# Two-layer hybrid trunk: RWKV, LRU, retention and SSD mixers with FFN

A Trainium2 kernel in Tile, and a series of changes to it. Each change is traced through the code, then its result is given.

The kernel runs `DEPTH` = 2 layers over `T` = 528 tokens, kept as features on partitions and projected in two halves of 264 tokens. `Stream` loads weight units by DMA and splits them into high and low parts, and `big` accumulates three matmuls per slice in a PSUM bank. Inside `layer`, recurrent mixers such as `rwkv_core`, `ssd_core` and `ret_core` walk four chunks of 128 tokens and a tail of 16, carrying a state tile from chunk to chunk. PSUM is shared by three pools: `psb` and `psr` with three slots each and `psm` with two. The scheduler derives the waits for tile data from tile accesses; a tile gets its slot at its first write and gives it back after its last access.

## The inputs

The reference program's inputs, by name, type and shape:

~~~text
x: float32 [1, 512, 1024]
meta_tokens: float32 [16, 1024]
pre_mix_norm: float32 [2, 1024]
post_mix_norm: float32 [2, 1024]
pre_ffn_norm: float32 [2, 1024]
post_ffn_norm: float32 [2, 1024]
w_in: float32 [2, 1024, 3332]
w_out: float32 [2, 1024, 1024]
ssd_conv_w: float32 [2, 4, 768]
ssd_conv_b: float32 [2, 768]
ssd_dt_bias: float32 [2, 4]
ssd_a_log: float32 [2, 4]
ssd_d: float32 [2, 4]
ssd_norm_w: float32 [2, 256]
rwkv_mu: float32 [2, 1024]
rwkv_w0: float32 [2, 256]
rwkv_w2: float32 [2, 64, 256]
rwkv_a0: float32 [2, 256]
rwkv_a2: float32 [2, 64, 256]
rwkv_g2: float32 [2, 128, 256]
rwkv_k_k: float32 [2, 256]
rwkv_k_a: float32 [2, 256]
rwkv_r_k: float32 [2, 4, 64]
rwkv_ln_w: float32 [2, 256]
rwkv_ln_b: float32 [2, 256]
lru_conv_w: float32 [2, 4, 256]
lru_conv_b: float32 [2, 256]
lru_wa: float32 [2, 4, 64, 64]
lru_ba: float32 [2, 256]
lru_wx: float32 [2, 4, 64, 64]
lru_bx: float32 [2, 256]
lru_lambda: float32 [2, 256]
ret_gn_w: float32 [2, 256]
ffn_w_gate: float32 [2, 1024, 2816]
ffn_w_up: float32 [2, 1024, 2816]
ffn_w_down: float32 [2, 2816, 1024]
~~~

## The kernel

This version passes the check below. Parts that the changes do not touch are left out, as marked.

~~~python
from collections import deque
from contextlib import ExitStack
import numpy as np
import concourse.bass as bass
import concourse.tile as tile
from concourse import mybir
from concourse._compat import with_exitstack
F32 = mybir.dt.float32
F32R = mybir.dt.float32r
I32 = mybir.dt.int32
AF = mybir.ActivationFunctionType
ALU = mybir.AluOpType
AX = mybir.AxisListType
PSUM = bass.MemoryType.PSUM
D = 1024
KD = 8
T = 528
NMETA = 16
DEPTH = 2
FT = 22
HALF = ((0, 264), (264, 264))
CHUNKS = ((0, 128), (128, 128), (256, 128), (384, 128), (512, 16))
NORM_EPS = 1e-6
RWKV_GN_EPS = 64e-5
RET_GN_EPS = 1e-5
UW = 540
_RW, _LR, _RE = 1028, 2052, 2564
IN_TILES = {
# ... lines 29 to 35 left out
IN_ORDER = list(IN_TILES)
NU_IN = len(IN_ORDER)
UNITS = NU_IN + 8 + 2 * FT + FT
Y_ORDER = ["rwkv0", "rwkv1", "lru0", "lru1", "ret0", "ret1", "ssd0", "ssd1"]
COLS = {}
NCOL = 0
# ... lines 42 to 50 left out
def constants():
# ... lines 52 to 62 left out
    for b in (8, 16, 32):
        m = (row[:, None] // (2 * b) == c[None, :] // b) & (row[:, None] % (2 * b) >= b)
        out[f"lev{b}"] = m.astype(np.float64)
    out["bm8"] = (row[:, None] // 8 == np.arange(64)[None, :] // 8).astype(np.float64)
    out["id8"] = (row[:, None] % 8 == np.arange(8)[None, :]).astype(np.float64)
    out["tri"] = (p[:, None] <= p[None, :]).astype(np.float64)
    out["trirev"] = (p[:, None] > p[None, :]).astype(np.float64)
    out["negm"] = np.where(p[:, None] <= p[None, :], 0.0, -1e30)
    reset = np.ones((128, T))
    reset[:, ::64] = 0.0
    lg = np.log1p(-np.exp2(-5.0 - np.arange(4)))
    sc = 32.0 ** -0.5
    rel = p[None, :] - p[:, None]
    dec = np.where(rel[:, None, :] >= 0, np.exp(np.maximum(rel, 0)[:, None, :] * lg[None, :, None]), 0.0) * sc
    out["decT"] = dec.reshape(128, 512)
    hd = p // 32
    out["qdec"] = np.exp((p[None, :] + 1) * lg[hd][:, None])
    out["kdec"] = np.exp((127 - p)[:, None] * lg[hd][None, :]) * sc
    out["rblk"] = (hd[:, None] == (np.arange(256) // 64)[None, :]).astype(np.float64)
    out["hmask"] = (hd[:, None] == np.arange(4)[None, :]).astype(np.float64)
    out["gC"] = np.exp(128 * lg[hd])[:, None]
    half = 16
    freqs = (np.float32(10000.0) ** (-np.arange(half, dtype=np.float32) / np.float32(half))).astype(np.float32)
    ang = (np.arange(T, dtype=np.float32)[None, :] * freqs[p % 16][:, None]).astype(np.float32).astype(np.float64)
    rope = np.stack([np.cos(ang), np.sin(ang) * np.where(p % 32 < 16, -1.0, 1.0)[:, None], reset], axis=1)
    off, n = {}, 0
# ... lines 89 to 92 left out
CONST, COFF, ROPE = constants()
@with_exitstack
def trunk(ctx, tc, hT, wstream, wdt, cols, lora, lruw, const, rope, out, dbg=None):
    nc = tc.nc
    V, S, G, PE = nc.vector, nc.scalar, nc.gpsimd, nc.tensor
    dbg = dbg or {}
    cpool = ctx.enter_context(tc.tile_pool(name="cpool", bufs=1))
    wraw = ctx.enter_context(tc.tile_pool(name="wraw", bufs=3))
    whl = ctx.enter_context(tc.tile_pool(name="whl", bufs=3))
    ap = ctx.enter_context(tc.tile_pool(name="ap", bufs=16))
    up = ctx.enter_context(tc.tile_pool(name="up", bufs=NU_SLOTS))
    small = ctx.enter_context(tc.tile_pool(name="small", bufs=2))
    dram = ctx.enter_context(tc.tile_pool(name="dram", bufs=1, space=bass.MemoryType.DRAM))
    psb = ctx.enter_context(tc.tile_pool(name="psb", bufs=3, space=PSUM))
    psr = ctx.enter_context(tc.tile_pool(name="psr", bufs=3, space=PSUM))
    psm = ctx.enter_context(tc.tile_pool(name="psm", bufs=2, space=PSUM))
    ident = cpool.tile([128, 128], F32, name="ident")
    cst = cpool.tile([128, CONST.shape[1] - 128], F32, name="cst")
    def C(name, a=0, b=None):
        o, w = COFF[name]
        return cst[:, o - 128 + a : o - 128 + (w if b is None else b)]
    blk64 = C("blk64")
    id64 = cpool.tile([128, 64], F32, name="id64")
    ones = cpool.tile([128, 128], F32, name="ones")
    V.memset(ones, 1.0)
    eps_c = cpool.tile([128, 1], F32, name="eps_c")
    V.memset(eps_c, NORM_EPS)
    uid = [0]
    def nm(s):
        uid[0] += 1
        return f"{s}_{uid[0]}"
    def mx(shape=(128, 512)):
        return psm.tile(list(shape), F32, tag="mx", name=nm("mx"))
    def mxr(shape=(128, 512)):
        return psr.tile(list(shape), F32, tag="r", name=nm("mr"))
    def U(name, dt=F32, w=T):
        t = up.tile([128, UW], dt, tag="u", name=nm(name))
        return t[:, :w]
    def stt(eng, out, in0, scalar, in1, op0, op1):
        eng.scalar_tensor_tensor(out=out, in0=in0, scalar=scalar, in1=in1, op0=op0, op1=op1)
    def tt(eng, out, in0, in1, op):
        eng.tensor_tensor(out=out, in0=in0, in1=in1, op=op)
    def ts(eng, out, in0, s1, s2, op0, op1):
        eng.tensor_scalar(out=out, in0=in0, scalar1=s1, scalar2=s2, op0=op0, op1=op1)
    def mul(eng, out, a, b):
        tt(eng, out, a, b, ALU.mult)
    def add(eng, out, a, b):
        tt(eng, out, a, b, ALU.add)
    def sub(eng, out, a, b):
        tt(eng, out, a, b, ALU.subtract)
    def behind(after):
        stack = ExitStack()
        for a in after:
            stack.enter_context(tc.issue_after(a.ins))
        return stack
    last_hilo = []
    def hilo(hi, lo, src):
        last_hilo[:] = (S.copy(out=hi, in_=src), V.tensor_tensor(out=lo, in0=src, in1=hi.bitcast(F32), op=ALU.subtract))
    def rsqrt_small(v, n, m):
        r = small.tile([128, 32], F32, tag="rs_r", name=nm("rs_r"))[:n, :m]
        t = small.tile([128, 32], F32, tag="rs_t", name=nm("rs_t"))[:n, :m]
        hm = small.tile([128, 32], F32, tag="rs_h", name=nm("rs_h"))[:n, :m]
# ... lines 155 to 161 left out
    def softplus_small(x, n, m):
        tl = lambda s: small.tile([128, 32], F32, tag="sp_" + s, name=nm("sp"))[:n, :m]
# ... lines 164 to 175 left out
        o = small.tile([128, 32], F32, tag="sp_o", name=nm("sp_o"))[:n, :m]
        stt(V, o, p, 2.0, y, ALU.mult, ALU.add)
        return o
    class Stream:
        LA = 2
        def __init__(self):
            self.raw, self.q, self.extra = {}, deque(), {}
            self.nd = self.ns = self.ng = 0
        def dma(self):
            if self.nd < DEPTH * UNITS:
                r = wraw.tile([128, 1024], F32, tag="raw", name=nm("raw"))
                nc.sync.dma_start(out=r, in_=wstream[self.nd])
                self.raw[self.nd] = r
                self.nd += 1
        def split(self, after=()):
            with behind(after):
                self._split()
        def _split(self):
# ... lines 194 to 200 left out
            hi = pool.tile([128, 8, 128], F32R, tag="whi", name=nm("whi"), bufs=bufs)
            lo = pool.tile([128, 8, 128], F32R, tag="wlo", name=nm("wlo"), bufs=bufs)
# ... lines 203 to 206 left out
        def get(self):
            while self.ns <= self.ng + self.LA and self.ns < DEPTH * UNITS:
                self.split()
            self.ng += 1
            return self.q.popleft()
    W = Stream()
    def rstd_bc(accs, n, keep=None, prior=None):
# ... lines 214 to 219 left out
        if keep is None:
            rc = small.tile([128, 4], F32, tag="rc", name=nm("rc"))[:m, :nch]
# ... lines 222 to 237 left out
    class SumSq:
        def __init__(self, n):
            self.n, self.acc, self.cnt = n, None, 0
        def add(self, srcs):
            sq = pair_tile("sq", self.n)
            if isinstance(srcs, (list, tuple)):
                for a, src in enumerate(srcs):
                    S.activation(out=sq[:, a, :], in_=src, func=AF.Square)
            else:
                self.last = S.activation(out=sq, in_=srcs, func=AF.Square)
            self.merge(sq)
        def merge(self, sq):
            sq = sq.rearrange("p a b -> p (a b)")
            if self.cnt == 0:
                self.acc = sq
            else:
                add(V, self.acc, self.acc, sq)
            self.cnt += 1
        def rstd(self, **kw):
            w = self.acc.shape[1]
            return rstd_bc([self.acc[:, a : a + self.n] for a in range(0, w, self.n)], self.n, **kw)
    def pair(name, n, where=None):
        if where is up:
            t = up.tile([128, UW], F32R, tag="u", name=nm(name))
        else:
            t = (where or ap).tile([128, 528], F32R, tag="act", name=nm(name))
        t = t[:, 0 : 2 * n].rearrange("p (a b) -> p a b", a=2)
        return t[:, 0, :], t[:, 1, :]
    def split_half(name, src, n, pool=None):
        hi, lo = pair(name, n, pool)
        hilo(hi, lo, src)
        return hi, lo
    def norm_half(hs, n, wcol, ss, first=False):
        r = ss.rstd()
        res = []
# ... lines 273 to 280 left out
    def scaled_parts(t, n, wcol, k):
        hi, lo = pair("hn", n)
        S.activation(out=hi, in_=t, func=AF.Copy, scale=wcol[:, k : k + 1])
        stt(V, lo, t, wcol[:, k : k + 1], hi.bitcast(F32), ALU.mult, ALU.subtract)
        return hi, lo
    def pair_tile(name, n):
        return U(name, w=2 * n).rearrange("p (a b) -> p a b", a=2)
    def load_h(src, s, n, engines=(nc.sync,), tile=pair_tile):
        hs = [tile("h", n) for _ in range(KD // 2)]
        for k, t in enumerate(hs):
            engines[k % len(engines)].dma_start(out=t, in_=src[:, 2 * k : 2 * k + 2, s : s + n])
        return hs
    def big(ps, wt, acts, first, last):
        m = len(wt)
        for i, ((whi, wlo), (ahi, alo)) in enumerate(zip(wt, acts)):
            PE.matmul(ps, lhsT=whi, rhs=ahi, start=first and i == 0, stop=False)
            PE.matmul(ps, lhsT=whi, rhs=alo, start=False, stop=False)
            PE.matmul(ps, lhsT=wlo, rhs=ahi, start=False, stop=last and i == m - 1)
    def bank(n, i=0):
        return (psb.tile([128, 512], F32, tag="big", name=nm("pb")) if i == 0 else mxr())[:, :n]
    def product(w, acts, n, i=0):
        ps = bank(n, i)
        big(ps, [(w[0][:, k, :], w[1][:, k, :]) for k in range(KD)], acts, True, True)
        return ps
    colt = []
    def P(l, name, a=0, b=None):
        o, w = COLS[name]
        return colt[l][:, o + a : o + (w if b is None else b)]
    h_first = [load_h(hT, *HALF[0], engines=(nc.sync,))]
    for l in range(DEPTH):
        colt.append(cpool.tile([128, NCOL], F32, name=f"cols{l}"))
    nc.scalar.dma_start(out=colt[0], in_=cols[0])
    W.dma()
    nc.sync.dma_start(out=ident, in_=const[:, 0:128])
    W.dma()
    h_first.append(load_h(hT, *HALF[1], engines=(nc.sync,)))
    W.dma()
    nc.sync.dma_start(out=colt[1], in_=cols[1])
    nc.sync.dma_start(out=cst, in_=const[:, 128:])
    hn = [None, None]
    def first_norm(i):
        ss = SumSq(HALF[i][1])
        for t in h_first[i]:
            ss.add(t)
        if i == 0:
            W.split((ss.last,))
        hn[i] = norm_half(h_first[i], HALF[i][1], P(0, "pre_mix"), ss, i == 0)
    warm = cpool.tile([128, 1], F32, name="warm")
    S.activation(out=warm, in_=eps_c, func=AF.Sqrt)
    first_norm(0)
    with behind(tuple(last_hilo)):
        add(V, id64, ident[:, 0:64], ident[:, 64:128])
    first_hilo = tuple(last_hilo)
    with behind(first_hilo):
        lam_in = cpool.tile([128, 4], F32, name="lam_in")
        for l in range(DEPTH):
            V.tensor_scalar(out=lam_in[:, 2 * l : 2 * l + 2], in0=P(l, "lam"), scalar1=-1.0, scalar2=None, op0=ALU.mult)
        sp8 = cpool.tile([128, 4], F32, name="sp8")
        V.tensor_scalar(out=sp8, in0=softplus_small(lam_in, 128, 4), scalar1=8.0, scalar2=None, op0=ALU.mult)
        nsp8 = cpool.tile([128, 4], F32, name="nsp8")
        V.tensor_scalar(out=nsp8, in0=sp8, scalar1=-1.0, scalar2=None, op0=ALU.mult)
        der = []
        for l in range(DEPTH):
            d = {}
            def tl(name, w):
                return cpool.tile([128, w], F32, name=f"{name}{l}")
# ... lines 347 to 355 left out
    def tok_stats(y, n, var, c, tag):
        sq = small.tile([128, 256], F32, tag=tag, name=nm("gn_sq"), bufs=1)[:n]
        S.activation(out=sq, in_=y, func=AF.Square)
        V.tensor_reduce(out=var[:n, c, :], in_=sq.rearrange("p (h e) -> p h e", h=4), axis=AX.X, op=ALU.add)
    def gn_scale(var, eps):
        f = var.rearrange("p a b -> p (a b)")
        ts(V, f, f, 1.0 / 64, eps, ALU.mult, ALU.add)
        return rsqrt_small(f, 128, 20)
    def layer(l, halves, second, y_out):
# ... lines 365 to 367 left out
        cp = lctx.enter_context(tc.tile_pool(name=f"mix{l}", bufs=1))
        def finish(name, yf):
            k = Y_ORDER.index(name)
            for i, (s, n) in enumerate(halves):
                y_out[i][k] = split_half("y", yf[:, s : s + n], n)
        def proj_half(w, i, evac, b=0):
            s, n = HALF[i]
            evac(product(w, hn[i], n, b), s, n)
        def proj(evac):
            w = W.get()
            for i in range(2):
                proj_half(w, i, evac)
        def copy_to(dst, func=AF.Copy):
            return lambda ps, s, n: S.activation(out=dst[:, s : s + n], in_=ps, func=func)
        spilled, live = {}, {}
        def spill(name, func=AF.Copy):
            t = U("sp_" + name)
            proj(copy_to(t, func))
            dst = dram.tile([128, T], F32, name=nm("spill"))
            nc.sync.dma_start(out=dst, in_=t)
            spilled[name] = dst
        def keep(name, func=AF.Copy):
            live[name] = U(name)
            proj(copy_to(live[name], func))
        def fetch(name):
            if name in live:
                return live[name]
            t = U(name + "f")
            nc.sync.dma_start(out=t, in_=spilled[name])
            return t
        mu_idx = {"r0": 0, "r1": 1, "k0": 2, "k1": 3, "v0": 4, "v1": 5, "lat": 6, "glat": 7}
        rw = {}
        lora_t = cp.tile([128, 512], F32, tag="lora", name=nm("lora"))
        with behind(first_hilo):
            nc.scalar.dma_start(out=lora_t, in_=lora[l])
        edge = cp.tile([128, 8], F32, tag="edge", name=nm("edge"))
# ... lines 404 to 408 left out
            def f(ps, s, n):
                tmp = rw["tmp"]()[:, 0 : n + 1]
                S.activation(out=tmp[:, 1 : n + 1], in_=ps, func=AF.Copy, scale=mu)
                if s == 0:
                    V.memset(tmp[:, 0:1], 0.0)
                    S.copy(out=edge[:, i : i + 1], in_=tmp[:, n : n + 1])
                else:
                    S.copy(out=tmp[:, 0:1], in_=edge[:, i : i + 1])
                stt(V, dst[:, s : s + n], ps, omu, tmp[:, 0:n], ALU.mult, ALU.add)
            return f
        def rwkv_lat():
            S.activation(out=rw["lat"][0:64], in_=rw["lat"][0:64], func=AF.Tanh)
        def rwkv_reset(pp):
            rw["reset"] = pp.tile([128, T], F32, tag="reset", name=nm("reset"), bufs=1)
            nc.scalar.dma_start(out=rw["reset"], in_=rope[:, 2])
        def slots(t, j, i0, i1):
            for c, i in ((0, i0), (1, i1)):
                yield (t[:, j, 0:4, c, i, :],
                       lambda x, c=c: x[:, 0:512].rearrange("p (a b c) -> p a b c", a=4, b=2)[:, :, c, :],
                       lambda x, o, c=c: x[:, 0:520].rearrange("p (a b c) -> p a b c", a=4, b=2)[:, :, c, o : o + 64])
            yield t[:, j, 4, 0, i0, 0:16], lambda x: x[:, 512:528], lambda x, o: x[:, 520 + o : 536 + o]
        def rwkv_decays(pp, js):
            lat = rw["lat"]
            for j in js:
                rw[f"ld{j}"], rw[f"a{j}"] = (pp.tile([128, UW], F32, tag="pre", name=nm(x))[:, :T] for x in ("ld", "a"))
                for s, n in HALF:
                    for rows, dst, b in ((slice(0, 64), rw[f"ld{j}"], "w0"), (slice(64, 128), rw[f"a{j}"], "a0")):
                        ps = mxr()[:, :n]
                        PE.matmul(ps, lhsT=lora_t[rows, 128 * j : 128 * j + 128], rhs=lat[rows, s : s + n], start=True, stop=True)
                        S.activation(out=dst[:, s : s + n], in_=ps, func=AF.Sigmoid, bias=Pl(b, j, j + 1))
        def rwkv_pre(j, pp):
            Up = lambda name, w=T: pp.tile([128, UW], F32, tag="pre", name=nm(name))[:, :w]
# ... lines 441 to 450 left out
            nr = small.tile([128, 12], F32, tag="kk_n", name=nm("kk_n"))[:88]
# ... lines 452 to 481 left out
            for dst, f, e in slots(rw["BK"], j, 0, 1):
                mul(V, dst, f(a), f(c))
            V.tensor_copy(rw["PC"][:, j, :], E1[:, 0:520].rearrange("p (a b) -> p a b", b=65)[:, :, 64])
        def rwkv_bonus(j):
            r, k, v = rw[f"r{j}"], rw[f"k{j}"], rw[f"v{j}"]
            stt(V, r, r, Pl("r_k", j, j + 1), k, ALU.mult, ALU.mult)
            bv_t[j] = cp.tile([128, T], F32, tag="bv", name=nm("bv"), bufs=2)
            for s, n in HALF:
                ps = mxr()[:, :n]
                PE.matmul(ps, lhsT=blk64, rhs=r[:, s : s + n], start=True, stop=True)
                mul(V, bv_t[j][:, s : s + n], ps, v[:, s : s + n])
            S.activation(out=bv_t[j], in_=bv_t[j], func=AF.Identity, bias=Pl("ln_b", j, j + 1))
        def token_major(cp, tag, n=5):
            t = cp.tile([128, n, 256], F32, tag=tag, name=nm("yc"))
            return [t[:, c, :] for c in range(n)]
        def rwkv_core(rp):
            core = lambda name, shape, bufs=1: rp.tile(shape, F32, tag="rc_" + name, name=nm(name), bufs=bufs)
            AR, BK, PC = rw["AR"], rw["BK"], rw["PC"]
            states = [core(f"S{i}", [128, 2, 128]) for i in range(3)]
            for t in states:
                G.memset(t, 0.0)
            var = cp.tile([128, 5, 4], F32, tag="rc_var", name=nm("var"))
            V.memset(var, 1.0)
            yc = token_major(cp, "rc_yc")
            St = None
            h3 = lambda x: x.rearrange("p (h e) -> p h e", e=64)
            Ur = (slice(0, 64), slice(64, 128))
            Vr = (slice(64, 128), slice(0, 64))
            Ac = (slice(64, 128), slice(0, 64))
            Rc = (slice(0, 64), slice(64, 128))
            for p in range(5):
                tail = p == 4
                cs = (0,) if tail else (0, 1)
                nt = 16 if tail else 128
                nu = 64 if tail else 128
                nci = len(cs)
                ur = slice(0, nu)
                pt1, pt2 = mxr(), mxr()
                for c in cs:
                    for j in range(2):
# ... lines 522 to 526 left out
                RZ = core("RZ", [128, 2, 4, 128])
                BT = core("BT", [128, 2, 4, 64])
# ... lines 529 to 531 left out
                GM = []
# ... lines 533 to 596 left out
                for h in range(4):
                    for c in cs:
                        j, hh = divmod(h, 2)
                        PE.matmul(pa[Ur[c], 64 * h : 64 * h + 64], lhsT=GM[hh][Vr[c], j, c, Ac[c]],
                                  rhs=RZ[Vr[c], c, h, 0:64], start=True, stop=True)
                for c in cs:
                    S.copy(out=RZ[Ur[c], c, :, 64:128], in_=h3(pa[Ur[c], 0:256]))
                pw = mxr()
                for h in range(4):
                    for c in cs:
                        PE.matmul(pw[Ur[c], 128 * h : 128 * h + 128], lhsT=Zt[Ur[c], h, :],
                                  rhs=RZ[Ur[c], c, h, :], start=True, stop=True)
                Wt = core("Wt", [128, 4, 64])
                pw4 = pw.rearrange("p (h e) -> p h e", h=4)
                S.copy(out=Wt[ur], in_=pw4[ur, :, 0:64])
                for c in cs:
                    S.copy(out=RZ[Ur[c], c, :, 0:64], in_=pw4[Ur[c], :, 64:128])
                QT = core("QT", [128, 2, 2, 64])
                GT = core("GT", [128, 2, 2, 64])
                pqs = [mxr() for _ in cs]
                for j in range(2):
                    for c in cs:
                        for hh in range(2):
                            PE.matmul(pqs[c][64 * hh : 64 * hh + 64, 64 * j : 64 * j + 64], lhsT=Wt[Ur[c], 2 * j + hh, :],
                                      rhs=GM[hh][Ur[c], j, c, Rc[c]], start=True, stop=True)
                if not tail:
                    for j in range(2):
                        for c in cs:
                            for hh in range(2):
                                PE.matmul(pqs[c][64 * hh : 64 * hh + 64, 128 + 64 * j : 192 + 64 * j],
                                          lhsT=Wt[Ur[c], 2 * j + hh, :], rhs=BT[Ur[c], c, 2 * j + hh, :], start=True, stop=True)
                for c in cs:
                    add(V, QT[:, c], pqs[c][:, 0:128].rearrange("p (j e) -> p j e", j=2), AR[:, :, p, c, 0 if c == 0 else 2, :])
                if not tail:
                    for c in cs:
                        add(V, GT[:, c], pqs[c][:, 128:256].rearrange("p (j e) -> p j e", j=2),
                            id64.unsqueeze(1).to_broadcast([128, 2, 64]))
                py = mxr()
                for j in range(2):
                    for hh in range(2):
                        for c in cs:
                            o = 64 * c
                            PE.matmul(py[o : o + 64, 128 * j + 64 * hh : 128 * j + 64 * hh + 64],
                                      lhsT=GM[hh][:, j, c, Rc[c]], rhs=RZ[:, c, 2 * j + hh, 0:64],
                                      start=j == 0 and hh == 0, stop=St is None and c == 0, skip_group_check=True)
                if not tail:
                    pst = mxr()[:, 0:256].rearrange("p (c j e) -> p c j e", c=2, j=2)
                    for c in cs:
                        for j in range(2):
                            for hh in range(2):
                                PE.matmul(pst[64 * hh : 64 * hh + 64, c, j, :], lhsT=BT[:, c, 2 * j + hh, :],
                                          rhs=RZ[:, c, 2 * j + hh, 0:64], start=c == 0 and j == 0, stop=St is None and c == 0,
                                          skip_group_check=True)
                for c in cs:
                    o = 64 * c
                    if St is not None:
                        for j in range(2):
                            PE.matmul(py[o : o + 64, 128 * j : 128 * j + 128], lhsT=QT[:, c, j, :], rhs=St[:, j, :],
                                      start=False, stop=True, skip_group_check=True)
                    if not tail:
                        Sn = states[(2 * p + c) % 3]
                        hs = [slice(64 * hh, 64 * hh + 64) for hh in range(2)]
                        for j in range(2):
                            for r in hs:
                                if St is not None:
                                    PE.matmul(pst[r, c, j, :], lhsT=GT[r, c, j, :], rhs=St[r, j, r], start=False, stop=True,
                                              skip_group_check=True)
                        for r in hs:
                            tt(V, Sn[r, :, r], pst[r, c], PC[r, :, 2 * p + c : 2 * p + c + 1].to_broadcast([64, 2, 64]), ALU.mult)
                        St = Sn
                m = small.tile([128, 4], F32, tag="gn_m", name=nm("gn_m"))[:nt]
                V.tensor_reduce(out=m, in_=h3(py[:nt, 0:256]), axis=AX.X, op=ALU.add)
                V.tensor_scalar(out=m, in0=m, scalar1=1.0 / 64, scalar2=None, op0=ALU.mult)
                tt(V, h3(yc[p][:nt]), h3(py[:nt, 0:256]), m.unsqueeze(2).to_broadcast([nt, 4, 64]), ALU.subtract)
                tok_stats(yc[p][:nt], nt, var, p, "rw_sq")
                if p == 1:
                    rwkv_bonus(0)
                    rwkv_bonus(1)
            rw["var"], rw["yc"] = var, yc
        def rwkv_final():
            h3 = lambda x: x.rearrange("p (h e) -> p h e", e=64)
            yc = rw["yc"]
            rs = gn_scale(rw["var"], RWKV_GN_EPS)
            yf = bv_t
            for p, (t0, n) in enumerate(CHUNKS):
                mul(V, h3(yc[p][:n]), h3(yc[p][:n]), rs[:n, 4 * p : 4 * p + 4].unsqueeze(2).to_broadcast([n, 4, 64]))
                pt = mxr()
                for j in range(2):
# ... lines 685 to 693 left out
        def conv(name, wname, bname, i):
            xp = U(name + "p", w=T + 3)
            V.memset(xp[:, 0:3], 0.0)
            proj(lambda ps, s, n: S.copy(out=xp[:, 3 + s : 3 + s + n], in_=ps))
            t = U(name + "c")
            w = Pl(wname, 4 * i, 4 * i + 4)
            S.activation(out=t, in_=xp[:, 0:T], func=AF.Identity, scale=w[:, 0:1], bias=Pl(bname, i, i + 1))
            for q in range(1, 4):
                stt(V, t, xp[:, q : q + T], w[:, q : q + 1], t, ALU.mult, ALU.add)
            return t
        def ssd_conv(name, i):
            t = conv(name, "sconv", "sconv_b", i)
            S.activation(out=t, in_=t, func=AF.Silu)
            sd[name] = t
        def ssd_dt(cp):
            w4 = cp.tile([128, KD, 4], F32, tag="wdt", name=nm("wdt"))
            w8 = cp.tile([128, KD, 8], F32R, tag="wdt8", name=nm("wdt8"))
# ... lines 711 to 723 left out
            tl = lambda name, k=5: cp.tile([128, k, 4], F32, tag=name, name=nm(name))
# ... lines 725 to 730 left out
            add(V, dt, dt, lo)
            add(V, dt, dt, Pl("dtb").unsqueeze(1).to_broadcast([128, 5, 4]))
            f = lambda x: x.rearrange("p a b -> p (a b)")
            V.tensor_copy(f(dt), softplus_small(f(dt), 128, 20))
            dta = tl("dta")
            mul(V, dta, dt, d["A"].unsqueeze(1).to_broadcast([128, 5, 4]))
            pa = mx()
            PE.matmul(pa[:, 0:16], lhsT=C("tri"), rhs=f(dta)[:, 0:16], start=True, stop=True)
            PE.matmul(pa[0:16, 16:20], lhsT=C("tri")[0:16, 0:16], rhs=f(dta)[0:16, 16:20], start=True, stop=True)
            PE.matmul(pa[:, 32:48], lhsT=C("trirev"), rhs=f(dta)[:, 0:16], start=True, stop=True)
            PE.matmul(pa[:, 64:80], lhsT=ones, rhs=f(dta)[:, 0:16], start=True, stop=True)
            acs, ea, dec, tot = tl("acs"), tl("eacs"), tl("sdec", 4), tl("stot", 4)
            V.memset(acs[:, 4, :], 0.0)
            V.tensor_copy(f(acs)[:, 0:16], pa[:, 0:16])
            V.tensor_copy(f(acs)[0:16, 16:20], pa[0:16, 16:20])
            S.activation(out=f(ea), in_=f(acs), func=AF.Exp)
            S.activation(out=f(dec), in_=pa[:, 32:48], func=AF.Exp)
            S.activation(out=f(tot), in_=pa[:, 64:80], func=AF.Exp)
            sd.update(dt=dt, dta=dta, acs=acs, ea=ea, dec=dec, tot=tot)
        def ssd_core(cp):
            core = lambda name, shape, bufs=1: cp.tile(shape, F32, tag="sc_" + name, name=nm(name), bufs=bufs)
            h4 = lambda x: x.rearrange("p (h e) -> p h e", h=4)
            St = None
            yf = [cp.tile([128, T], F32, tag="syf", name=nm("syf"), bufs=2) for _ in range(2)]
            for c, (t0, n) in enumerate(CHUNKS):
                tk = slice(t0, t0 + n)
                tail = c == 4
                pt = mx()
                for i, name in enumerate(("x0", "x1") if tail else ("x0", "x1", "B0", "B1")):
                    PE.transpose(pt[:n, 128 * i : 128 * i + 128], sd[name][:, tk], ident)
                xdt = core("xdt", [128, 4, 64])
                tt(V, xdt[:n], h4(pt[:n, 0:256]), sd["dt"][:n, c, :].unsqueeze(2).to_broadcast([n, 4, 64]), ALU.mult)
                if not tail:
                    Bt = core("Bt", [128, 256])
                    S.copy(out=Bt, in_=pt[:, 256:512])
                    xdd = core("xdd", [128, 4, 64])
                    tt(G, xdd, xdt, sd["dec"][:, c, :].unsqueeze(2).to_broadcast([128, 4, 64]), ALU.mult)
                pb = mx()
                for h in range(4):
                    PE.matmul(pb[:, 128 * h : 128 * h + n], lhsT=sd["dta"][:n, c, h : h + 1].to_broadcast([n, 128]),
                              rhs=C("tri")[:n, :n], start=True, stop=True)
                pc = mx()
                for g in range(2):
                    PE.matmul(pc[:n, 128 * g : 128 * g + n], lhsT=sd[f"B{g}"][:, tk], rhs=sd[f"C{g}"][:, tk], start=True, stop=True)
                L = core("L", [128, 4, 128])
                for h in range(4):
                    stt(V, L[:n, h, :n], pb[:n, 128 * h : 128 * h + n], sd["acs"][:n, c, h : h + 1], C("negm")[:n, :n],
                        ALU.subtract, ALU.min)
                S.activation(out=L[:n, :, :n], in_=L[:n, :, :n], func=AF.Exp)
                for g in range(2):
                    tt(V, L[:n, 2 * g : 2 * g + 2, :n], L[:n, 2 * g : 2 * g + 2, :n],
                       pc[:n, 128 * g : 128 * g + n].unsqueeze(1).to_broadcast([n, 2, n]), ALU.mult)
                py = mx()
                for h in range(4):
                    PE.matmul(py[:n, 64 * h : 64 * h + 64], lhsT=L[:n, h, :n], rhs=xdt[:n, h, :], start=True, stop=True)
                ysb = core("ysb", [128, 256])
                if St is None:
                    S.copy(out=ysb[:n], in_=py[:n, 0:256])
                else:
                    for g in range(2):
# ... lines 791 to 811 left out
        def ssd_final():
            yf = sd["yf"]
            for j in range(2):
# ... lines 815 to 821 left out
                v = small.tile([128, 8], F32, tag="ss_v", name=nm("ss_v"))[:88, 0:6]
# ... lines 823 to 833 left out
        def lru_w(cp):
            lr["w"] = cp.tile([128, 4, 128], F32, tag="lruw", name=nm("lruw"))
            with behind(first_hilo):
                nc.scalar.dma_start(out=lr["w"], in_=lruw[l])
        def lru_x(j):
            lr[j] = conv(f"lx{j}", "lconv", "lconv_b", j)
# ... lines 840 to 856 left out
        def lru_y(j):
            gb = fetch(f"lg{j}")
            mul(V, lr[j], lr[j], gb)
        re = {}
        def ret_tables():
            re["cos"], re["sin"] = U("cos"), U("sin")
            nc.scalar.dma_start(out=re["cos"], in_=rope[:, 0])
            nc.scalar.dma_start(out=re["sin"], in_=rope[:, 1])
        def ret_rope(name):
            sw = fetch(name)
            t, o = U(name + "c"), U(name)
            mul(V, t, sw, re["cos"])
            V.stream_shuffle(out=o, in_=sw, mask=[(i + 16) % 32 for i in range(32)])
            mul(V, o, o, re["sin"])
            add(V, o, o, t)
            re[name] = o
            return t
        def ret_q():
            qd = ret_rope("rq")
            mul(V, qd[:, 0:512].rearrange("p (a b) -> p a b", a=4), re["rq"][:, 0:512].rearrange("p (a b) -> p a b", a=4),
                C("qdec").unsqueeze(1).to_broadcast([128, 4, 128]))
            mul(V, qd[:, 512:528], re["rq"][:, 512:528], C("qdec", 0, 16))
            re["qd"] = qd
        def ret_core(cp):
            core = lambda name, shape, bufs=1: cp.tile(shape, F32, tag="re_" + name, name=nm(name), bufs=bufs)
            h4 = lambda x: x.rearrange("p (h e) -> p h e", h=4)
            var = core("var", [128, 5, 4], 1)
            V.memset(var, 1.0)
            yc = token_major(cp, "re_yc")
            v = [fetch("rv0"), fetch("rv1")]
            R = None
            for c, (t0, n) in enumerate(CHUNKS):
                tk = slice(t0, t0 + n)
                tail = c == 4
                pt = mx()
                for j in range(2):
                    PE.matmul(pt[:n, 128 * j : 128 * j + 128], lhsT=v[j][:, tk], rhs=C("cent"), start=True, stop=True)
                if not tail:
                    PE.transpose(pt[:n, 256:384], re["rk"][:, tk], ident)
                vt = core("vt", [128, 256])
                S.copy(out=vt[:n], in_=pt[:n, 0:256])
                qx = core("qx", [128, 4, 128])
                tt(V, qx[:, :, :n], re["rq"][:, tk].unsqueeze(1).to_broadcast([128, 4, n]),
                   C("hmask").unsqueeze(2).to_broadcast([128, 4, n]), ALU.mult)
                psc = mx().rearrange("p (h t) -> p h t", h=4)
                PE.matmul(psc[:n, :, :n], lhsT=re["rk"][:, tk], rhs=qx[:, :, :n], start=True, stop=True)
                sc = core("sc", [128, 4, 128])
                mul(V, sc[:n, :, :n], psc[:n, :, :n], C("decT").rearrange("p (h t) -> p h t", h=4)[:n, :, :n])
                py = mx()
                if R is not None:
                    PE.matmul(py[:n, 0:256], lhsT=re["qd"][:, tk], rhs=R, start=True, stop=False)
                for h in range(4):
                    PE.matmul(py[:n, 64 * h : 64 * h + 64], lhsT=sc[:n, h, :n], rhs=vt[:n, 64 * h : 64 * h + 64],
                              start=R is None, stop=R is None or h == 3)
                if not tail:
                    kd = core("kd", [128, 128])
                    mul(V, kd, pt[:, 256:384], C("kdec"))
                    pk = mx()
                    PE.matmul(pk[:, 0:256], lhsT=kd, rhs=vt, start=True, stop=True)
                    Rn = core("R", [128, 256], 2)
                    mul(V, Rn, pk[:, 0:256], C("rblk"))
                    if R is not None:
                        stt(V, Rn, R, C("gC"), Rn, ALU.mult, ALU.add)
                    R = Rn
                S.copy(out=yc[c][:n], in_=py[:n, 0:256])
                tok_stats(py[:n, 0:256], n, var, c, "re_sq")
            re["var"], re["yc"] = var, yc
        def ret_final():
            h4 = lambda x: x.rearrange("p (h e) -> p h e", h=4)
            yc = re["yc"]
            rs = gn_scale(re["var"], RET_GN_EPS)
            g = [fetch("rg0"), fetch("rg1")]
            for c, (t0, n) in enumerate(CHUNKS):
                mul(V, h4(yc[c][:n]), h4(yc[c][:n]), rs[:n, 4 * c : 4 * c + 4].unsqueeze(2).to_broadcast([n, 4, 64]))
                pt = mxr()
                for j in range(2):
                    PE.transpose(pt[:, 128 * j : 128 * j + n], yc[c][:n, 128 * j : 128 * j + 128], ident[:n, :n])
                    stt(V, g[j][:, t0 : t0 + n], pt[:, 128 * j : 128 * j + n], Pl("gn_w", j, j + 1),
                        g[j][:, t0 : t0 + n], ALU.mult, ALU.mult)
        names = IN_ORDER[:7]
        with tc.tile_pool(name=f"wxi{l}", bufs=4) as wx:
            for q in range(3, 7):
# ... lines 939 to 941 left out
            rw["tmp"] = lambda: wx.tile([128, HALF[0][1] + 1], F32, tag="mixed", name=nm("mixed"), bufs=2)
# ... lines 943 to 948 left out
            for q in range(2, 7):
                proj_half(ws[q], 0, evac[q], q % 2)
            for q, (w, f) in enumerate(zip(ws, evac)):
                proj_half(w, 1, f, q % 2)
                if q == 0:
                    rwkv_lat()
        with tc.tile_pool(name=f"rw{l}", bufs=1) as rp:
            rw["AR"] = rp.tile([128, 2, 5, 2, 3, 64], F32, tag="AR", name=nm("AR"))
            rw["BK"] = rp.tile([128, 2, 5, 2, 2, 64], F32, tag="BK", name=nm("BK"))
            rw["PC"] = rp.tile([128, 2, 8], F32, tag="PC", name=nm("PC"))
            with tc.tile_pool(name=f"pre{l}", bufs=10) as pp:
# ... lines 960 to 969 left out
            with tc.tile_pool(name=f"core{l}", bufs=1) as rc:
                rwkv_core(rc)
        late = lctx.enter_context(tc.tile_pool(name=f"late{l}", bufs=20))
        UL = lambda name: late.tile([128, T], F32, tag="late", name=nm(name))
# ... lines 974 to 1000 left out
    rb = [cpool.tile([128, HALF[0][1]], F32, name=f"rb{i}") for i in range(2)]
    rc2 = [cpool.tile([128, 2, 4], F32, name=f"rc{i}") for i in range(2)]
    def post_half(srcs, r, n, store, hs, wcol=None, sq=True):
        parts = []
        for q in range(KD // 2):
# ... lines 1006 to 1016 left out
    def run_layer(l, second, h_in):
# ... lines 1018 to 1028 left out
        h_new = dram.tile([128, KD, T], F32, name=nm("hdram"))
        hn2, ss2 = [None, None], [None, None]
        g = [[None, None] for _ in range(FT)]
        def gate_up(f, i, wg, wu, pool=up):
            n = halves[i][1]
            pg, pu = product(wg, hn2[i], n), product(wu, hn2[i], n, 1)
            if f == 0:
                S.copy(out=rb[i][:, :n], in_=ss2[i].rstd(keep=rc2[i]))
            gf = U("gf", w=n)
            mul(V, gf, pg, rb[i][:, :n])
            S.activation(out=gf, in_=gf, func=AF.Silu)
            mul(V, gf, gf, pu)
            g[f][i] = split_half("g", gf, n, pool)
        sqs = [None, None]
        def evac(ps, dst, m, i, wname, sums):
            if m % 2 == 0:
                sqs[i] = pair_tile("sq", halves[i][1])
            S.activation(out=sqs[i][:, m % 2, :], in_=ps, func=AF.Square)
            S.activation(out=dst[m // 2][:, m % 2, :], in_=ps, func=AF.Copy, scale=P(l, wname, m, m + 1))
            if m % 2:
                sums[i].merge(sqs[i])
        with ExitStack() as octx:
            wx = octx.enter_context(tc.tile_pool(name=f"wxo{l}", bufs=6))
# ... lines 1052 to 1055 left out
            with tc.tile_pool(name=f"op{l}", bufs=16) as op:
                op_pair = lambda name, n: op.tile([128, 528], F32, tag="o", name=nm(name))[:, : 2 * n].rearrange("p (a b) -> p a b", a=2)
# ... lines 1058 to 1060 left out
                def out_half(m, i, w):
                    n = halves[i][1]
                    ps = product(w, y[i], n, i)
                    evac(ps, o[i], m, i, "post_mix", sums)
                def chain(i):
                    s, n = halves[i]
                    store = lambda q, t: nc.sync.dma_start(out=h_new[:, 2 * q : 2 * q + 2, s : s + n], in_=t)
                    ss2[i], hn2[i] = post_half(o[i], sums[i].rstd(), n, store, hs[i], P(l, "pre_ffn"))
# ... lines 1069 to 1085 left out
        with tc.tile_pool(name=f"ff{l}", bufs=NU2_SLOTS) as ff:
# ... lines 1087 to 1094 left out
            h_out = None if last else dram.tile([128, KD, T], F32, name=nm("hdram"))
            pss = {}
            def down(u, w, i):
                n = halves[i][1]
                q = 8 * u
                while q < 8 * u + 8:
# ... lines 1101 to 1107 left out
                    if k + cnt == FT:
                        if m % 2 == 0:
                            od[i].append(ap.tile([128, 528], F32, tag="act", name=nm("od"))[:, : 2 * n].rearrange("p (a b) -> p a b", a=2))
                        evac(pss[m, i], od[i], m, i, "post_ffn", sums)
                    q += cnt
            def end(i):
                s, n = halves[i]
                hs = load_h(h_mid, s, n)
                if last:
                    store = lambda q, t: (nc.sync, nc.scalar)[q % 2].dma_start(out=out[:, 2 * q : 2 * q + 2, s - NMETA : s - NMETA + n], in_=t)
                else:
                    store = lambda q, t: nc.sync.dma_start(out=h_out[:, 2 * q : 2 * q + 2, s : s + n], in_=t)
                ss, _ = post_half(od[i], sums[i].rstd(prior=rc2[i]), n, store, hs, sq=not last)
                if not last:
                    hn[i] = norm_half(hs, n, P(l + 1, "pre_mix"), ss)
# ... lines 1123 to 1140 left out
NU_SLOTS = 16
NU2_SLOTS = 32
def layout(inp):
    f = {k: np.asarray(v) for k, v in inp.items()}
    L = DEPTH
    h = np.concatenate([f["meta_tokens"], f["x"][0]], axis=0)
    hT = np.ascontiguousarray(h.T.reshape(KD, 128, T).transpose(1, 0, 2))
    def tiles(w):
        K, M = w.shape
        return w.reshape(K // 128, 128, M // 128, 128).transpose(2, 1, 0, 3)
# ... lines 1151 to 1165 left out
    def col(v):
        return v.reshape(-1, 128).T
# ... lines 1168 to 1194 left out
_NAMES = ["hT", "wstream", "wdt", "cols", "lora", "lruw", "const", "rope"]
def kernel(**inputs):
# ... lines 1197 to 1200 left out
    for name, a in zip(_NAMES, layout(inputs)):
        a = np.ascontiguousarray(a)
        arrays[f"in_{name}_dram"] = a
        args.append(nc.dram_tensor(f"in_{name}_dram", a.shape, mybir.dt.from_np(a.dtype), kind="ExternalInput").ap())
    o = nc.dram_tensor("out_0_dram", (128, KD, T - NMETA), F32, kind="ExternalOutput").ap()
# ... lines 1206 to 1211 left out
~~~

## The check

Each version is built for the chip and then run in the instruction-level simulator with its race detector on. The run must end, and the outputs must be finite and agree with the reference within bounds. A version can fail by a data race (a PSUM bank conflict among them), a semaphore race, a deadlock, NaN or inf, wrong values, a read of memory that it has not written, or a refusal by the build. The simulator fills memory that was never written with NaN and refuses most reads of bytes that still belong to an earlier tile. Tile gives a tile its slot at its first write; tiles of one tag take their slots in the order in which the code first writes them, while other ready work may be reordered; a deadlock over slots is found when the kernel is built.

## Change 1, to the kernel above

~~~diff
--- before.py
+++ after.py
@@ -79,7 +79,7 @@
     out["qdec"] = np.exp((p[None, :] + 1) * lg[hd][:, None])
     out["kdec"] = np.exp((127 - p)[:, None] * lg[hd][None, :]) * sc
     out["rblk"] = (hd[:, None] == (np.arange(256) // 64)[None, :]).astype(np.float64)
-    out["hmask"] = (hd[:, None] == np.arange(4)[None, :]).astype(np.float64)
+    out["hmask"] = (hd[:, None] % 2 == np.arange(2)[None, :]).astype(np.float64)
     out["gC"] = np.exp(128 * lg[hd])[:, None]
     half = 16
     freqs = (np.float32(10000.0) ** (-np.arange(half, dtype=np.float32) / np.float32(half))).astype(np.float32)
@@ -117,6 +117,8 @@
     V.memset(ones, 1.0)
     eps_c = cpool.tile([128, 1], F32, name="eps_c")
     V.memset(eps_c, NORM_EPS)
+    eps_r = cpool.tile([128, 1], F32, name="eps_r")
+    V.memset(eps_r, RET_GN_EPS)
     uid = [0]
     def nm(s):
         uid[0] += 1
@@ -880,9 +882,7 @@
         def ret_core(cp):
             core = lambda name, shape, bufs=1: cp.tile(shape, F32, tag="re_" + name, name=nm(name), bufs=bufs)
             h4 = lambda x: x.rearrange("p (h e) -> p h e", h=4)
-            var = core("var", [128, 5, 4], 1)
-            V.memset(var, 1.0)
-            yc = token_major(cp, "re_yc")
+            yr = core("yr", [128, 2, T])
             v = [fetch("rv0"), fetch("rv1")]
             R = None
             for c, (t0, n) in enumerate(CHUNKS):
@@ -895,19 +895,26 @@
                     PE.transpose(pt[:n, 256:384], re["rk"][:, tk], ident)
                 vt = core("vt", [128, 256])
                 S.copy(out=vt[:n], in_=pt[:n, 0:256])
-                qx = core("qx", [128, 4, 128])
-                tt(V, qx[:, :, :n], re["rq"][:, tk].unsqueeze(1).to_broadcast([128, 4, n]),
-                   C("hmask").unsqueeze(2).to_broadcast([128, 4, n]), ALU.mult)
-                psc = mx().rearrange("p (h t) -> p h t", h=4)
-                PE.matmul(psc[:n, :, :n], lhsT=re["rk"][:, tk], rhs=qx[:, :, :n], start=True, stop=True)
+                qx = core("qx", [128, 2, 128])
+                tt(V, qx[:, :, :n], re["rq"][:, tk].unsqueeze(1).to_broadcast([128, 2, n]),
+                   C("hmask").unsqueeze(2).to_broadcast([128, 2, n]), ALU.mult)
+                psc = [mx()[:, 0:256].rearrange("p (h t) -> p h t", h=2) for _ in range(2)]
+                for i in range(2):
+                    rows = slice(64 * i, 64 * i + 64)
+                    PE.matmul(psc[i][:n, :, :n], lhsT=re["rk"][rows, tk], rhs=qx[rows, :, :n], start=True, stop=True)
                 sc = core("sc", [128, 4, 128])
-                mul(V, sc[:n, :, :n], psc[:n, :, :n], C("decT").rearrange("p (h t) -> p h t", h=4)[:n, :, :n])
+                for i in range(2):
+                    hs = slice(2 * i, 2 * i + 2)
+                    mul(V, sc[:n, hs, :n], psc[i][:n, :, :n], C("decT").rearrange("p (h t) -> p h t", h=4)[:n, hs, :n])
                 py = mx()
                 if R is not None:
-                    PE.matmul(py[:n, 0:256], lhsT=re["qd"][:, tk], rhs=R, start=True, stop=False)
+                    for j in range(2):
+                        PE.matmul(py[:, 128 * j : 128 * j + n], lhsT=R[:, 128 * j : 128 * j + 128], rhs=re["qd"][:, tk],
+                                  start=j == 0, stop=False, skip_group_check=True)
                 for h in range(4):
-                    PE.matmul(py[:n, 64 * h : 64 * h + 64], lhsT=sc[:n, h, :n], rhs=vt[:n, 64 * h : 64 * h + 64],
-                              start=R is None, stop=R is None or h == 3)
+                    j, hh = divmod(h, 2)
+                    PE.matmul(py[64 * hh : 64 * hh + 64, 128 * j : 128 * j + n], lhsT=vt[:n, 64 * h : 64 * h + 64], rhs=sc[:n, h, :n],
+                              start=R is None and j == 0, stop=True, skip_group_check=True)
                 if not tail:
                     kd = core("kd", [128, 128])
                     mul(V, kd, pt[:, 256:384], C("kdec"))
@@ -918,21 +925,21 @@
                     if R is not None:
                         stt(V, Rn, R, C("gC"), Rn, ALU.mult, ALU.add)
                     R = Rn
-                S.copy(out=yc[c][:n], in_=py[:n, 0:256])
-                tok_stats(py[:n, 0:256], n, var, c, "re_sq")
-            re["var"], re["yc"] = var, yc
+                S.copy(out=yr[:, :, tk], in_=py[:, 0:256].rearrange("p (j t) -> p j t", j=2)[:, :, :n])
+            re["yr"] = yr
         def ret_final():
-            h4 = lambda x: x.rearrange("p (h e) -> p h e", h=4)
-            yc = re["yc"]
-            rs = gn_scale(re["var"], RET_GN_EPS)
+            yr = re["yr"]
             g = [fetch("rg0"), fetch("rg1")]
-            for c, (t0, n) in enumerate(CHUNKS):
-                mul(V, h4(yc[c][:n]), h4(yc[c][:n]), rs[:n, 4 * c : 4 * c + 4].unsqueeze(2).to_broadcast([n, 4, 64]))
-                pt = mxr()
-                for j in range(2):
-                    PE.transpose(pt[:, 128 * j : 128 * j + n], yc[c][:n, 128 * j : 128 * j + 128], ident[:n, :n])
-                    stt(V, g[j][:, t0 : t0 + n], pt[:, 128 * j : 128 * j + n], Pl("gn_w", j, j + 1),
-                        g[j][:, t0 : t0 + n], ALU.mult, ALU.mult)
+            for j in range(2):
+                sq = UL("rsq")
+                S.activation(out=sq, in_=yr[:, j, :], func=AF.Square)
+                for s, n in HALF:
+                    ps = mxr()[:, :n]
+                    PE.matmul(ps, lhsT=blk64, rhs=sq[:, s : s + n], start=True, stop=True)
+                    S.activation(out=sq[:, s : s + n], in_=ps, func=AF.Sqrt, scale=1.0 / 64, bias=eps_r)
+                V.reciprocal(out=sq, in_=sq)
+                stt(V, g[j], yr[:, j, :], Pl("gn_w", j, j + 1), g[j], ALU.mult, ALU.mult)
+                mul(V, g[j], g[j], sq)
         names = IN_ORDER[:7]
         with tc.tile_pool(name=f"wxi{l}", bufs=4) as wx:
             for q in range(3, 7):
~~~

The change makes `ret_core` compute retention output with features on partitions, scores the heads in pairs, and moves group normalisation into `ret_final` through `blk64` sums. Two things are to be checked: whether the two `psm` slots can serve `pt`, both `psc` tiles and `py` in written order, and whether the start flags on `py` clear each quadrant before its sums and never between them.

`psm` has `bufs=2` and all `mx()` tiles share tag `mx`. A chunk first writes `pt`, `psc[0]`, `psc[1]`, `py` and, outside the tail, `pk`. `pt` is read by the copy into `vt` and by `mul(V, kd, pt[:, 256:384], C("kdec"))`; each `psc[i]` only by its product into `sc`. These readers need no later `mx` tile, so each slot is handed on and no circle forms. The score matmuls use rows 0–63 and 64–127. The Trainium skill's page "PSUM — Partial Sum Buffer" forbids two row tiles in one bank and quadrant without ordering; `psc[0]` and `psc[1]` occupy two banks, or one bank passed on after the Vector read.

In chunk 0 `R` is None: `h` = 0 starts on partitions 0–63 and `h` = 1 on 64–127, each clearing its own quadrants. `h` = 2 and 3 have no start and overwrite cleared columns 128–255. Later, the `j == 0` product with `R` clears all four quadrants, `j` = 1 overwrites, and the four head matmuls add without a start. No clear falls inside a sum.

Verdict: it passes the check.

Result: the version passed the check.

## Change 2, to the kernel above

~~~diff
--- before.py
+++ after.py
@@ -619,12 +619,6 @@
                         for hh in range(2):
                             PE.matmul(pqs[c][64 * hh : 64 * hh + 64, 64 * j : 64 * j + 64], lhsT=Wt[Ur[c], 2 * j + hh, :],
                                       rhs=GM[hh][Ur[c], j, c, Rc[c]], start=True, stop=True)
-                if not tail:
-                    for j in range(2):
-                        for c in cs:
-                            for hh in range(2):
-                                PE.matmul(pqs[c][64 * hh : 64 * hh + 64, 128 + 64 * j : 192 + 64 * j],
-                                          lhsT=Wt[Ur[c], 2 * j + hh, :], rhs=BT[Ur[c], c, 2 * j + hh, :], start=True, stop=True)
                 for c in cs:
                     add(V, QT[:, c], pqs[c][:, 0:128].rearrange("p (j e) -> p j e", j=2), AR[:, :, p, c, 0 if c == 0 else 2, :])
                 if not tail:
~~~

The change removes the matmuls that multiply `Wt` by `BT` into columns 128 to 255 of the `pqs` tiles. Two things are to be checked: whether every column of `pqs[c]` read by the additions into `QT` and `GT` is written in that iteration, and whether `GT` holds the transition that the `pst` matmul needs to carry `St` to the next chunk.

`pqs = [mxr() for _ in cs]` takes one `psr` bank for each `c`. The matmuls left write `pqs[c][64 * hh : 64 * hh + 64, 64 * j : 64 * j + 64]` with `j` and `hh` in 0 and 1, which is columns 0–127 on all 128 partitions. The addition into `QT` reads exactly `pqs[c][:, 0:128]`. The addition into `GT` reads `pqs[c][:, 128:256]`, and no instruction of the iteration writes those columns. The pool's three slots have already served other tag `r` tiles: those of `rwkv_decays` filled columns 0–263 and `pw` all 512. Columns 128–255 therefore still belong to an earlier tile, and the simulator refuses the read, first reached at `p` = 0.

`GT` is meant to be `Wt` times `BT` plus `id64`. It would now be stale sums plus `id64`, so a chip would carry a wrong state. That second fault comes later: `St` is None at `c` = 0, so `GT` first enters `pst` at `c` = 1, after the refused addition.

Verdict: it reads memory that it has not written, or goes out of bounds.

Result: the version read memory that it had not written, or went out of bounds.

~~~text
RuntimeError: Attempt to read data for psum tensor mr_203_1288 (id: 51) accessed memory that's potentially conflicting with
  - mr_181_1151 (line 127, id: 42)
~~~

## Change 3, to the kernel above

~~~diff
--- before.py
+++ after.py
@@ -112,7 +112,6 @@
         o, w = COFF[name]
         return cst[:, o - 128 + a : o - 128 + (w if b is None else b)]
     blk64 = C("blk64")
-    id64 = cpool.tile([128, 64], F32, name="id64")
     ones = cpool.tile([128, 128], F32, name="ones")
     V.memset(ones, 1.0)
     eps_c = cpool.tile([128, 1], F32, name="eps_c")
@@ -328,8 +327,6 @@
     warm = cpool.tile([128, 1], F32, name="warm")
     S.activation(out=warm, in_=eps_c, func=AF.Sqrt)
     first_norm(0)
-    with behind(tuple(last_hilo)):
-        add(V, id64, ident[:, 0:64], ident[:, 64:128])
     first_hilo = tuple(last_hilo)
     with behind(first_hilo):
         lam_in = cpool.tile([128, 4], F32, name="lam_in")
@@ -497,9 +494,6 @@
         def rwkv_core(rp):
             core = lambda name, shape, bufs=1: rp.tile(shape, F32, tag="rc_" + name, name=nm(name), bufs=bufs)
             AR, BK, PC = rw["AR"], rw["BK"], rw["PC"]
-            states = [core(f"S{i}", [128, 2, 128]) for i in range(3)]
-            for t in states:
-                G.memset(t, 0.0)
             var = cp.tile([128, 5, 4], F32, tag="rc_var", name=nm("var"))
             V.memset(var, 1.0)
             yc = token_major(cp, "rc_yc")
@@ -612,7 +606,7 @@
                 for c in cs:
                     S.copy(out=RZ[Ur[c], c, :, 0:64], in_=pw4[Ur[c], :, 64:128])
                 QT = core("QT", [128, 2, 2, 64])
-                GT = core("GT", [128, 2, 2, 64])
+                GT = core("GT", [128, 2, 2, 128])
                 pqs = [mxr() for _ in cs]
                 for j in range(2):
                     for c in cs:
@@ -628,9 +622,14 @@
                 for c in cs:
                     add(V, QT[:, c], pqs[c][:, 0:128].rearrange("p (j e) -> p j e", j=2), AR[:, :, p, c, 0 if c == 0 else 2, :])
                 if not tail:
+                    pgs = [mxr() for _ in cs]
+                    for j in range(2):
+                        for c in cs:
+                            PE.matmul(pgs[c][:, 128 * j : 128 * j + 128], lhsT=Wt[Ur[c], 2 * j : 2 * j + 2, :],
+                                      rhs=BT[Ur[c], c, 2 * j : 2 * j + 2, :], start=True, stop=True)
                     for c in cs:
-                        add(V, GT[:, c], pqs[c][:, 128:256].rearrange("p (j e) -> p j e", j=2),
-                            id64.unsqueeze(1).to_broadcast([128, 2, 64]))
+                        add(V, GT[:, c], pgs[c][:, 0:256].rearrange("p (j e) -> p j e", j=2),
+                            ident.unsqueeze(1).to_broadcast([128, 2, 128]))
                 py = mxr()
                 for j in range(2):
                     for hh in range(2):
@@ -640,13 +639,11 @@
                                       lhsT=GM[hh][:, j, c, Rc[c]], rhs=RZ[:, c, 2 * j + hh, 0:64],
                                       start=j == 0 and hh == 0, stop=St is None and c == 0, skip_group_check=True)
                 if not tail:
-                    pst = mxr()[:, 0:256].rearrange("p (c j e) -> p c j e", c=2, j=2)
+                    pst = mxr().rearrange("p (c j e) -> p c j e", c=2, j=2)
                     for c in cs:
                         for j in range(2):
-                            for hh in range(2):
-                                PE.matmul(pst[64 * hh : 64 * hh + 64, c, j, :], lhsT=BT[:, c, 2 * j + hh, :],
-                                          rhs=RZ[:, c, 2 * j + hh, 0:64], start=c == 0 and j == 0, stop=St is None and c == 0,
-                                          skip_group_check=True)
+                            PE.matmul(pst[:, c, j, :], lhsT=BT[:, c, 2 * j : 2 * j + 2, :], rhs=RZ[:, c, 2 * j : 2 * j + 2, 0:64],
+                                      start=c == 0 and j == 0, stop=St is None and c == 0, skip_group_check=True)
                 for c in cs:
                     o = 64 * c
                     if St is not None:
@@ -654,15 +651,13 @@
                             PE.matmul(py[o : o + 64, 128 * j : 128 * j + 128], lhsT=QT[:, c, j, :], rhs=St[:, j, :],
                                       start=False, stop=True, skip_group_check=True)
                     if not tail:
-                        Sn = states[(2 * p + c) % 3]
-                        hs = [slice(64 * hh, 64 * hh + 64) for hh in range(2)]
+                        Sn = core("S", [128, 2, 128], 3)
                         for j in range(2):
-                            for r in hs:
-                                if St is not None:
-                                    PE.matmul(pst[r, c, j, :], lhsT=GT[r, c, j, :], rhs=St[r, j, r], start=False, stop=True,
-                                              skip_group_check=True)
-                        for r in hs:
-                            tt(V, Sn[r, :, r], pst[r, c], PC[r, :, 2 * p + c : 2 * p + c + 1].to_broadcast([64, 2, 64]), ALU.mult)
+                            if St is not None:
+                                PE.matmul(pst[:, c, j, :], lhsT=GT[:, c, j, :], rhs=St[:, j, :], start=False, stop=True,
+                                          skip_group_check=True)
+                        for j in range(2):
+                            stt(V, Sn[:, j, :], pst[:, c, j, :], PC[:, j, 2 * p + c : 2 * p + c + 1], blk64, ALU.mult, ALU.mult)
                         St = Sn
                 m = small.tile([128, 4], F32, tag="gn_m", name=nm("gn_m"))[:nt]
                 V.tensor_reduce(out=m, in_=h3(py[:nt, 0:256]), axis=AX.X, op=ALU.add)
~~~

The change forms `GT`, `pst` and the state for both heads of a pair in full-width matmuls, masks the state with `blk64`, and drops `id64` and the zeroed `states`. Two things are to be checked: whether the cross-head blocks now computed leave `St` block-diagonal and its diagonal blocks unaltered, and whether the three `psr` slots can serve `pqs`, `pgs`, `py` and `pst` in written order.

`GT[:, c, j, :]` is now 128 × 128: its diagonal 64-blocks are the old per-head products plus identity, its other blocks cross-head products. As `lhsT` against `St[:, j, :]`, output block (a, b) is the transpose of `GT` block (b, a) times the diagonal block b of `St`, provided `St` is block-diagonal. Diagonal outputs thus use only diagonal blocks of `GT`; the same holds for `BT` against `RZ`. The final `stt` multiplies by `PC` and by `blk64`, the per-head mask, so the finite cross blocks become 0 and `St` is block-diagonal again. `pst` fills 512 fp32, one bank; its single start at `c` = 0, `j` = 0 covers all partitions, and every later matmul overwrites clear columns or adds.

`psr` has three slots. `pqs[0]` and `pqs[1]` hold two; `pgs[0]` takes the third after the copies out of `pw`. The `QT` additions free the slots for `pgs[1]` and `py`, and a `GT` addition frees one for `pst`. Each of these readers waits only on tiles written earlier.

Verdict: it passes the check.

Result: the version passed the check.
